# A change to a kernel

A Trainium2 kernel in raw Bass. Each change is traced through the code before it is run; then its result is given, and at the end why.

## The inputs

From the reference program:

~~~python
D_MODEL = 1024
BATCH = 1
SEQ = 256
DEPTH = 1
N_BRANCH = 4
BRANCH_W = D_MODEL // 4
HEAD_DIM = 64
POOL_WINDOWS = (2, 4, 8, 16)
POOL_GROUP = BRANCH_W // len(POOL_WINDOWS)
FOX_HEADS = BRANCH_W // HEAD_DIM
DSA_HEADS = BRANCH_W // HEAD_DIM
IDX_HEADS = 4
IDX_DIM = 64
DSA_TOPK = 256
CONV_W = 31
CONV_CH = BRANCH_W
N_GROUPS = 4
EXPERTS_PER_GROUP = 4
N_EXPERTS = N_GROUPS * EXPERTS_PER_GROUP
TOP_K_INNER = 2
D_FF_EXPERT = D_MODEL // 2
Q_BLOCK = 128
LN_EPS = 1e-5
NEG_INF = -1e30
DEEPNORM_ALPHA = (2.0 * DEPTH) ** 0.25
DEEPNORM_BETA = (8.0 * DEPTH) ** -0.25
SPLIT_SIZES = (
    BRANCH_W,
    FOX_HEADS * HEAD_DIM,
    FOX_HEADS * HEAD_DIM,
    FOX_HEADS * HEAD_DIM,
    FOX_HEADS,
    DSA_HEADS * HEAD_DIM,
    HEAD_DIM,
    HEAD_DIM,
    IDX_HEADS * IDX_DIM,
    IDX_DIM,
    IDX_HEADS,
    2 * CONV_CH,
    N_BRANCH * D_MODEL,
)
P_TOTAL = sum(SPLIT_SIZES)
kernel_name = "hybrid_pool_fox_dsa_conv_hmoe_deepnorm"
def setup_inputs(seed: int = 0) -> dict:
    key = jax.random.key(seed)
    ks = jax.random.split(key, 32)
    L, D = DEPTH, D_MODEL
    f32 = jnp.float32
    nrm = lambda k, shape, s: (jax.random.normal(k, shape, f32) * s)
    return {
        "x": nrm(ks[0], (BATCH, SEQ, D), 1.0),
        "ln_in_g": 1.0 + nrm(ks[1], (D,), 0.05),
        "ln_in_b": nrm(ks[2], (D,), 0.05),
        "w_in": nrm(ks[3], (L, D, P_TOTAL), D ** -0.5),
        "b_forget": 3.0 + nrm(ks[4], (L, FOX_HEADS), 0.5),
        "b_gate": nrm(ks[5], (L, N_BRANCH * D), 0.1),
        "pool_w": nrm(ks[6], (L, len(POOL_WINDOWS), POOL_GROUP, POOL_GROUP), POOL_GROUP ** -0.5),
        "pool_scale": 1.0 + nrm(ks[7], (L, BRANCH_W), 0.1),
        "conv_dw": nrm(ks[8], (L, CONV_W, CONV_CH), CONV_W ** -0.5),
        "conv_b": nrm(ks[9], (L, CONV_CH), 0.02),
        "conv_ln_g": 1.0 + nrm(ks[10], (L, CONV_CH), 0.05),
        "conv_ln_b": nrm(ks[11], (L, CONV_CH), 0.05),
        "w_branch": nrm(ks[12], (L, N_BRANCH, BRANCH_W, D), BRANCH_W ** -0.5),
        "w_out": nrm(ks[13], (L, D, D), D ** -0.5 * DEEPNORM_BETA),
        "ln1_g": 1.0 + nrm(ks[14], (L, D), 0.05),
        "ln1_b": nrm(ks[15], (L, D), 0.05),
        "router_g": nrm(ks[16], (L, D, N_GROUPS), D ** -0.5),
        "router_g_b": nrm(ks[17], (L, N_GROUPS), 0.01),
        "router_e": nrm(ks[18], (L, D, N_EXPERTS), D ** -0.5),
        "router_e_b": nrm(ks[19], (L, N_EXPERTS), 0.01),
        "expert_w_gate": nrm(ks[20], (L, N_EXPERTS, D, D_FF_EXPERT), D ** -0.5),
        "expert_w_up": nrm(ks[21], (L, N_EXPERTS, D, D_FF_EXPERT), D ** -0.5),
        "expert_w_down": nrm(ks[22], (L, N_EXPERTS, D_FF_EXPERT, D), D_FF_EXPERT ** -0.5 * DEEPNORM_BETA),
        "ln2_g": 1.0 + nrm(ks[23], (L, D), 0.05),
        "ln2_b": nrm(ks[24], (L, D), 0.05),
    }
def setup_inputs(seed=0):
    import zlib
    import numpy as np
    out = dict(_drawn_inputs(seed))
    spreads = {}
    factors = {'b_forget': 37.096,
     'b_gate': 3.403,
     'conv_b': 5.38,
     'conv_ln_g': 3.383,
     'conv_ln_b': 5.323,
     'router_g_b': 24.32,
     'router_e_b': 24.201}
    for name, (base, spread) in spreads.items():
        noise = np.random.default_rng([zlib.crc32(name.encode()), seed]).standard_normal(out[name].shape)
        drawn = base * np.exp(spread * noise) if base else spread * noise
        out[name] = __import__('jax').numpy.asarray(drawn.astype(out[name].dtype))
    for name, factor in factors.items():
        out[name] = (out[name] * factor).astype(out[name].dtype)
    return out
~~~

## The kernel

This version passes the check below. Parts that the changes do not touch are left out, as marked.

~~~python
import concourse.bass as bass
from concourse import mybir
from contextlib import ExitStack
def hybrid_trunk_kernel(nc: bass.Bass, a: dict, out: bass.AP):
    F32 = mybir.dt.float32
    I32 = mybir.dt.int32
    ALU = mybir.AluOpType
    ACT = mybir.ActivationFunctionType
    AX = mybir.AxisListType
    P = 128
    T, D = a["x"].shape[1], a["x"].shape[2]
    TB = T // P
    KC = D // P
# ... lines 14 to 21 left out
    NG = a["router_g"].shape[2]
    NE = a["router_e"].shape[2]
# ... lines 24 to 36 left out
    ALPHA = 2.0 ** 0.25
# ... lines 38 to 54 left out
    vec_src, ROW, at = [], {}, 0
# ... lines 56 to 64 left out
        ROW[name] = at
        vec_src.append((at, src))
        at += src.shape[0]
    NROW = at
    NIN = 2 * KC
    ctx = ExitStack()
    with ctx:
        def sb(name, shape, dt=F32):
            return ctx.enter_context(nc.sbuf_tensor(name, shape, dt))
        def sem(name):
            return ctx.enter_context(nc.semaphore(name))
        SLOTS = 6
        RING = 8
        with ExitStack() as rooms:
            rounded = [rooms.enter_context(nc.sbuf_tensor(f"rounded{i}", [P, KC * HALF], mybir.dt.float32r))
# ... lines 80 to 85 left out
        def early(part, shape, rows=P):
            n = 1
            for d in shape:
                n *= d
            at = place[part]
            place[part] += n
            assert place[part] <= (1 if part == 0 else 2) * KC * HALF
            v = (xflat if part == 3 else gflat)[0:rows, at:at + n]
            if len(shape) == 2:
                v = v.rearrange("p (a b) -> p a b", b=shape[1])
            if len(shape) == 3:
                v = v.rearrange("p (a b c) -> p a b c", b=shape[1], c=shape[2])
            return v
        hT = sb("hT", [P, KC, T])
        lnp = sb("lnp", [P, 2, D])
        work = sb("work", [P, TB, D])
        ln1p = sb("ln1p", [P, 2, D])
        hn = sb("hn", [P, TB, D])
        vrows = early(0, [P], NROW)
        NGATE = NB * KC
        grows = early(0, [P], NGATE)
        vcol = sb("vcol", [P, NROW + NGATE])
        ident = sb("ident", [P, P])
        tri = sb("tri", [P, 3 * P])
        lflat = ln1p[:, :, :].rearrange("p a n -> p (a n)")
        causal = lflat[:, 0:T]
        dist = lflat[:, T:2 * T]
        disti = early(0, [T]).bitcast(I32)
        rcnt = early(3, [2, T])
        slot_no = sb("slot_no", [P, CAP])
        desc4 = sb("desc4", [P, NG])
# ... lines 117 to 122 stand in the diff
        dqT = early(3, [2, T])
        dkT = early(3, [T])
        fqT = early(0, [2, T])
        fkT = early(1, [2, T])
        fv = early(1, [TB, BW])
        misc = sb("misc", [P, TB, DH + 2 * NH])
        wflat = work[:, :, :].rearrange("p a n -> p (a n)")
        poolv, *pooled = [wflat[:, i * 2 * (PADP + T):(i + 1) * 2 * (PADP + T)]
                          .rearrange("p (c t) -> p c t", c=2) for i in range(3)]
        glu = early(3, [2, T])
        hpad = early(3, [2, PADC + T])
        convy = early(3, [2, T])
        poolT = early(3, [2, T])
        convT = hT[:, 2 * (NB - 1):2 * NB, :]
        fs = sb("fs", [P, 6, TB, NH])
        lsb = early(0, [TB, NH, P])
        cq = sb("cq", [P, TB, NH])
        fbias0 = early(1, [NH, P])
        fbias1 = early(1, [NH, T])
        rel = early(0, [NH, T])
        score = [sb(f"score{b}", [P, (b + 1) * P]) for b in range(TB)]
        top8 = sb("top8", [P, 8])
        logit = [lflat[:, 2 * T:D].rearrange("p (h k) -> p h k", h=NH), early(3, [NH, T])]
        alibi = lflat[:, D:2 * D].rearrange("p (h k) -> p h k", h=NH)
        probT = early(3, [2, NH * P])
# ... lines 148 to 160 stand in the diff
        silu_g = early(2, [DFF])
        assert place[2] <= KC * HALF
        moe_r = rounded[RING + 1]
        moe_at = [0]
        def moe_rounded(n):
            moe_at[0] += n
            return moe_r[:, moe_at[0] - n:moe_at[0]]
        disp = moe_rounded(TB * 4 * CAP).rearrange("p (t e s) -> p t e s", t=TB, e=4)
        comb = moe_rounded(2 * TB * P).rearrange("p (i n) -> p i n", i=2)
        yhi = moe_rounded(D)
        ylo = moe_rounded(D)
        place[2] = KC * HALF + moe_at[0]
        hexp = early(2, [DFF])
        hexT = early(2, [FC * P])
        MERGED_IN = (2, 3, 0, 7)
        h1lo = rounded[RING + 2][:, 0:TB * D].rearrange("p (t n) -> p t n", t=TB)
        h1hi = rounded[RING + 2][:, TB * D:2 * TB * D].rearrange("p (t n) -> p t n", t=TB)
        def by_rows(t):
            return work[:, t, :].rearrange("p (j q i) -> p j i q", i=4, q=P)
        def part_rows(part, t):
            return part[:, t, :].rearrange("p (j i q) -> p j i q", i=4, q=P)
        npass_f = sb("npass_f", [P, 8])
        npass_i = sb("npass_i", [P, 1], I32)
        acc = hn
        bank = ctx.enter_context(nc.psum_tensor("bank", [P, 8, HALF], F32))
# ... lines 186 to 191 left out
        s_small = sem("small_params_loaded")
        s_slot = [sem(f"slot{i}_loaded") for i in range(RING)]
        s_lnp = sem("ln_params_loaded")
# ... lines 195 to 234 left out
        s_lg = sem("logits_ready")
# ... lines 236 to 249 left out
        s_cbr = sem("convolution_branch_ready")
        s_up = sem("branch_projected")
        s_mixp = sem("branch_gated")
        s_mix = sem("branch_merged")
# ... lines 254 to 268 stand in the diff
        s_rank = sem("ranks_in_psum")
        s_tot = sem("expert_totals_in_psum")
        s_tab = sem("tables_ready")
# ... lines 272 to 278 stand in the diff
        m_xga = sem("first_or_third_gathered_chunks_out")
        m_xgd = sem("second_or_fourth_gathered_chunks_out")
        m_g0 = sem("expert_gate_first_chunks_used")
        m_g = sem("expert_gate_in_psum")
# ... lines 283 to 294 left out
        m_ylo = sem("expert_output_rest_rounded")
        m_c = sem("combined_in_psum")
        m_acc = sem("residual_sum_begun_or_added_to")
        s_dch = sem("vector_chain")
# ... lines 299 to 356 left out
        def _(sp):
            for t in range(TB):
                sp.dma_start(work[:, t, :], x_v[:, t, :]).then_inc(s_x[t], 16)
# ... lines 360 to 395 left out
            sp.dma_start(ln1p[:, 0, :], a["ln1_g"][0].partition_broadcast(P)).then_inc(s_lnp, 16)
            sp.dma_start(ln1p[:, 1, :], a["ln1_b"][0].partition_broadcast(P)).then_inc(s_lnp, 16)
# ... lines 398 to 403 left out
            def load_pairs(body, half, first):
                for n in range(first, BODY * 6):
                    before, bpart = divmod(n - RING + BODY * 6, 6)
                    sp.wait_ge(PART_USED[bpart], body * BODY + before - BODY + 1)
                    load_part(sp, half * BODY * 6 + n)
            load_pairs(0, 0, RING)
            load_pairs(1, 1, 0)
            sp.wait_ge(s_np, 1)
            npass = sp.value_load(npass_i[0:1, 0:1], min_val=1, max_val=PASSES)
            with sp.If(npass > 1):
# ... lines 414 to 420 stand in the diff
            sp.dma_start(out_v[:, 0, 0:HALF], work[:, 0, 0:HALF]).then_inc(s_out, 16)
            sp.wait_ge(s_fin, 3)
            sp.dma_start(out_v[:, 1, 0:HALF], work[:, 1, 0:HALF]).then_inc(s_out, 16)
            sp.wait_ge(s_out, 16 * 4)
        @block.gpsimd
        def _(pool):
            n = [0]
            def link(ins):
                n[0] += 1
                ins.then_inc(s_pch, 1)
                pool.wait_ge(s_pch, n[0])
            link(pool.memset(ident[:, :], 0.0))
            pool.affine_select(out=ident[:, :], in_=ident[:, :], compare_op=ALU.not_equal, fill=1.0, base=0,
# ... lines 434 to 442 left out
            link(pool.memset(tri[:, :], 1.0))
            link(pool.affine_select(out=tri[:, :], in_=tri[:, :], compare_op=ALU.is_ge, fill=0.0,
                                    base=-P, pattern=[[1, 3 * P]], channel_multiplier=-1))
            link(pool.iota(disti[:, :], [[1, T]], base=1, channel_multiplier=0))
            for g, w in enumerate(WINDOWS):
# ... lines 448 to 452 left out
            link(pool.iota(disti[:, 0:NG], [[-1, NG]], base=NG, channel_multiplier=0))
            link(pool.tensor_copy(desc4[:, :], disti[:, 0:NG]))
            pool.memset(hpad[:, :, 0:PADC], 0.0).then_inc(s_const, 1)
            def affine(t, dst, lnp, done):
                link(pool.tensor_tensor(dst[:, t, :], work[:, t, :], lnp[:, 0, :], ALU.mult))
                pool.tensor_tensor(dst[:, t, :], dst[:, t, :], lnp[:, 1, :], ALU.add).then_inc(done, 1)
            pw = a["pool_w"][0]
            for g in range(4):
                pool.dma_start(poolw[DH * (g % 2):DH * (g % 2) + DH, g // 2, :], pw[g]).then_inc(s_small, 16)
            pool.dma_start(rbias[:, 0:NG], a["router_g_b"][0].partition_broadcast(P)).then_inc(s_small, 16)
            pool.dma_start(rbias[:, NG:NG + NE], a["router_e_b"][0].partition_broadcast(P)).then_inc(s_small, 16)
# ... lines 464 to 469 stand in the diff
                affine(t, hn, lnp, s_hn)
            pool.wait_ge(s_xT, TB)
            pool.wait_ge(s_hn, TB)
# ... lines 473 to 475 left out
            for name in ("s_val", "s_conv"):
                for q in range(4):
                    c = slice(q * QUARTER, (q + 1) * QUARTER)
# ... lines 479 to 491 stand in the diff
            def root(t):
                nln[0] += 1
                act.wait_ge(s_var, nln[0])
                act.activation(mv[:, t, 3:4], mv[:, t, 2:3], ACT.Sqrt).then_inc(s_std, 1)
            def turned_rows(t, turned, bk, gain, bias, done, k0=0):
                act.wait_ge(turned, t + 1)
                for k in range(k0, k0 + KC // 2):
                    c = k - k0
                    last = act.activation(hT[:, k, t * P:(t + 1) * P],
                                          bank[:, bk + 2 * t + k0 // (KC // 2), c * P:(c + 1) * P],
                                          ACT.Identity, bias=vcol[:, ROW[bias] + k:ROW[bias] + k + 1],
                                          scale=vcol[:, ROW[gain] + k:ROW[gain] + k + 1])
                last.then_inc(done, 1)
# ... lines 505 to 510 left out
            for t in range(TB):
                turned_rows(t, s_xT, 0, "ln_in_g", "ln_in_b", s_hTa)
            loaded(act, "s_idx")
            act.dma_start(lnp[:, 0, :], a["ln_in_g"].partition_broadcast(P)).then_inc(s_lnp, 16)
            act.dma_start(lnp[:, 1, :], a["ln_in_b"].partition_broadcast(P)).then_inc(s_lnp, 16)
# ... lines 516 to 526 left out
            act.activation(iqT[:, :, :], u, ACT.Copy).then_inc(s_uout["iq"], 1)
# ... lines 528 to 534 left out
            act.activation(hT_part[0], hT[:, :, :], ACT.Copy).then_inc(s_hThi, 1)
# ... lines 536 to 545 left out
            act.activation(misc[:, :, :], u[:, :, 0:DH + 2 * NH], ACT.Copy).then_inc(s_uout["misc"], 1)
            relu(0)
            act.wait_ge(s_ls, 1)
            act.activation(fs[:, 2], fs[:, 1], ACT.Exp, scale=-1.0).then_inc(s_lsa, 1)
            u = unit("dq")
            act.activation(dqT[:, :, :], u, ACT.Copy, scale=SCALE).then_inc(s_uout["dq"], 1)
# ... lines 552 to 566 left out
            act.activation(fqT[:, :, :], u, ACT.Copy, scale=SCALE).then_inc(s_uout["fq"], 1)
            u = unit("fk")
            act.activation(fkT[:, :, :], u, ACT.Copy).then_inc(s_uout["fk"], 1)
            unit_rounded("s_conv", 6)
            u = unit("fv")
            act.activation(fv[:, :, :], u, ACT.Copy).then_inc(s_uout["fv"], 1)
            def exps(i):
                b = i % TB
                n = (b + 1) * P
                act.wait_ge(s_lg, i + 1)
                for hh in range(NH):
                    last = act.activation(logit[b][:, hh, 0:n], logit[b][:, hh, 0:n], ACT.Exp,
                                          bias=smx[:, i // TB, b, 0, hh:hh + 1],
# ... lines 580 to 582 left out
            def turned(kc):
# ... lines 584 to 589 left out
                act.activation(probT[:, kc, :], bank[:, 6, :], ACT.Copy).then_inc(s_pTo, 1)
            def branch(i):
                act.wait_ge(s_pv, 2 * (i + 1))
                act.wait_ge(s_hn, TB)
                act.activation(br_part[0][:, 1 + i], bank[:, 7, :].rearrange("p (j t) -> p j t", j=2),
                               ACT.Copy).then_inc(s_att, 1)
# ... lines 596 to 612 left out
            act.activation(poolv[:, :, PADP:PADP + T], u, ACT.Copy).then_inc(s_uout["pool"], 1)
# ... lines 614 to 657 left out
            act.activation(br_part[0][:, 0], poolT, ACT.Copy).then_inc(s_poolo, 1)
# ... lines 659 to 673 left out
            for c in range(2):
                last = act.activation(convT[:, c, :], bank[:, 7, c * T:(c + 1) * T], ACT.Silu,
                                      bias=vcol[:, ROW["conv_ln_b"] + c:ROW["conv_ln_b"] + c + 1],
                                      scale=vcol[:, ROW["conv_ln_g"] + c:ROW["conv_ln_g"] + c + 1])
# ... lines 678 to 680 left out
            act.wait_ge(s_lg, 2 * TB)
# ... lines 682 to 685 left out
            def merged_rounded(c):
                act.wait_ge(s_mix, c + 1)
                act.activation(merged_part(c, 0), gated(c)[:, 0, :], ACT.Copy).then_inc(s_mTo, 1)
            def w_out_rounded(q):
                for j in range(2):
                    c = slice(q * QUARTER, (q + 1) * QUARTER)
                    loaded(act, f"wo{j}")
                    act.activation(rounded[WO_PART[j][0]][:, c], ring[:, SLOT[f"wo{j}"], c], ACT.Copy)\
                        .then_inc(s_wohi, 1)
            for c in range(KC):
                merged_rounded(c)
# ... lines 697 to 717 stand in the diff
            gathered(1).then_inc(m_xgd, 1)
            act.wait_ge(s_np, 1)
            npass = act.value_load(npass_i[0:1, 0:1], min_val=1, max_val=PASSES)
            with act.Fori(0, act.snap(npass * (PAIRS // BODY))) as body:
                for j in range(BODY):
# ... lines 723 to 730 left out
                    act.activation(hexT[:, :], bank[:, 4, :], ACT.Copy).then_inc(m_hTo, 1)
                    act.wait_ge(m_y0, it + 1)
                    act.activation(yhi[:, 0:HALF], bank[:, 5, :], ACT.Copy).then_inc(m_yhi, 1)
# ... lines 734 to 737 left out
                    act.activation(yhi[:, HALF:D], bank[:, 6, :], ACT.Copy).then_inc(m_yhi, 1)
            root(0)
            root(1)
            for t in range(TB):
                act.wait_ge(s_fin, 2 * t + 2)
                act.dma_start(out_v[:, t, HALF:D], work[:, t, HALF:D]).then_inc(s_out, 16)
        @block.tensor
        def _(pe):
# ... lines 746 to 751 left out
            pe.transpose(bank[:, 4, 0:NIN], vrows[0:NIN, :], ident[0:NIN, 0:NIN]).then_inc(s_vT, 1)
            def turn_rows(ready, bk, done):
                for t in range(TB):
                    pe.wait_ge(ready, t + 1)
                    for k in range(KC):
                        c = k % (KC // 2)
                        last = pe.transpose(bank[:, bk + 2 * t + k // (KC // 2), c * P:(c + 1) * P],
                                            work[:, t, k * P:(k + 1) * P], ident[:, :])
                    last.then_inc(done, 1)
# ... lines 761 to 841 left out
            pe.transpose(bank[:, 7, NROW:NROW + NGATE], grows[:, :], ident[0:NGATE, 0:NGATE]).then_inc(s_vT, 1)
# ... lines 843 to 860 left out
            pe.wait_ge(s_lg, 1)
# ... lines 862 to 924 left out
            pe.wait_ge(s_lg, 2)
# ... lines 926 to 931 left out
            pe.wait_ge(s_lg, 3)
# ... lines 933 to 935 left out
            turn(3, 0)
            gate(5, 0)
            turn(3, 1)
# ... lines 939 to 945 stand in the diff
                last = pe.matmul(bank[r, 2 + g % 2, (g // 2) * T:(g // 2 + 1) * T], poolw[r, g // 2, :],
                                 pooled[0][r, g // 2, PADP:PADP + T], start=True, stop=True)
            last.then_inc(s_poolmm, 1)
# ... lines 949 to 952 left out
            for t in range(TB):
                for c in range(2):
                    last = pe.transpose(bank[:, 6, t * T + c * P:t * T + (c + 1) * P],
# ... lines 956 to 961 stand in the diff
                for t in range(TB):
                    last = pe.transpose(bank[:, 7, c * T + t * P:c * T + (t + 1) * P],
                                        glu[:, t, c * P:(c + 1) * P], ident[:, :])
# ... lines 965 to 968 left out
            def up(c):
# ... lines 970 to 974 left out
                if c >= 2:
                    pe.wait_ge(s_mixp, c - 1)
# ... lines 977 to 994 left out
            def out_part(c, t):
                for j in range(2):
                    w = [rounded_slot(i) for i in WO_PART[j]]
                    pe.wait_ge(s_mTlo, c + 1)
                    pe.wait_ge(s_wolo, c // 2 * 2 + j + 1)
                    for mpart, wpart in PRODUCTS:
                        last = pe.matmul(bank[:, 4 + 2 * t + j, :], merged_part(c, mpart)[:, t * P:(t + 1) * P],
                                         w[wpart][:, c, :], start=(c == 0 and mpart == wpart),
                                         stop=(c == KC - 1 and mpart == 1))
                    if c == KC - 1:
                        last.then_inc(s_o, 1)
                if (c, t) == (3, 1):
# ... lines 1007 to 1032 stand in the diff
            o = bank[:, 1, 0:TB * NE]
            pe.matmul(o[:, 0:TB * NE], tri[:, P:2 * P], mask.rearrange("p t e -> p (t e)"),
                      start=True, stop=False)
            pe.matmul(o[:, NE:2 * NE], tri[:, 2 * P:3 * P], mask[:, 0, :], start=False, stop=True)\
                .then_inc(s_rank, 1)
            pe.matmul(bank[:, 7, 0:NE], tri[:, 2 * P:3 * P], mask[:, 0, :], start=True, stop=False)
            pe.matmul(bank[:, 7, 0:NE], tri[:, 2 * P:3 * P], mask[:, 1, :], start=False, stop=True)\
                .then_inc(s_tot, 1)
            def gather(b):
                for k in (2 * b, 2 * b + 1):
                    for t in range(TB):
                        for part in (h1hi, h1lo):
                            last = pe.matmul(bank[:, 2 + b % 2, (k % 2) * 2 * P:(k % 2 + 1) * 2 * P],
                                             part[:, t, k * P:(k + 1) * P],
                                             disp[:, t].rearrange("p e s -> p (e s)"),
                                             start=(t == 0 and part is h1hi), stop=(t == TB - 1 and part is h1lo))
                last.then_inc(m_xg, 1)
            def merge(before, half):
                for t in range(TB):
                    for part in (yhi, ylo):
                        last = pe.matmul(bank[:, MERGED_IN[2 * half + t], :], comb[:, before % 2, t * P:(t + 1) * P],
                                         part[:, half * HALF:(half + 1) * HALF], start=(part is yhi),
                                         stop=(part is ylo))
                    last.then_inc(m_c, 1)
            pe.wait_ge(m_disp, 1)
            pe.wait_ge(s_h1hi, TB)
# ... lines 1059 to 1063 left out
            with pe.Fori(0, pe.snap(npass * (PAIRS // BODY))) as body:
                for j in range(BODY):
# ... lines 1066 to 1074 left out
                    pe.wait_ge(m_acc, it * 4 + 2)
                    for part in range(4):
                        if part == 1:
                            if j % 2 == 0:
                                pe.wait_ge(m_xga, group * 2 + 1)
                                gather(2)
                                pe.wait_ge(m_xgd, group * 2 + 1)
                                gather(3)
                            pe.wait_ge(m_wcur, it + 1)
                            for t in range(TB):
                                pe.transpose(bank[:, 7, t * P:(t + 1) * P], own[:, t].rearrange("p e s -> p (e s)"),
                                             ident[:, :])
# ... lines 1087 to 1093 left out
                        for k in range(FC):
                            if part < 2 and k % 2 == 0:
                                pe.wait_ge((m_xga, m_xgd)[k // 2], group * 2 + 1 + part)
                            for e in range(2):
                                c = P * (j % 2) + CAP * e
                                last = pe.matmul(bank[CAP * e:CAP * e + CAP, part // 2, :],
                                                 xg[:, FC * h + k, c:c + CAP],
                                                 w[:, e, k * HALF:(k + 1) * HALF],
# ... lines 1102 to 1108 stand in the diff
                    hexp_rows = hexp[:, :].rearrange("p (j q i) -> p j i q", i=2, q=P)
                    for f in range(FC):
                        last = pe.transpose(bank[:, 4, f * P:(f + 1) * P], hexp_rows[:, f // 2, f % 2, :],
                                            ident[:, :])
                    last.then_inc(m_hT, 1)
                    pe.wait_ge(m_silu, it + 1)
                    pe.wait_ge(m_ylo, it * 2 + 2)
                    merge(j + 1, 1)
                    def down(half, part):
                        w = weights(4 + part)
                        for f in (2 * part, 2 * part + 1):
                            for e in range(2):
                                last = pe.matmul(bank[CAP * e:CAP * e + CAP, 5 + half, :],
                                                 hexT[:, f * P + CAP * e:f * P + CAP * e + CAP],
                                                 w[:, e, f % 2 * D + half * HALF:f % 2 * D + (half + 1) * HALF],
# ... lines 1124 to 1129 left out
                    if j % 2:
                        pe.wait_ge(m_disp, group + 2)
                        pe.wait_ge(m_acc, it * 4 + 4)
# ... lines 1133 to 1136 left out
            pe.wait_ge(m_acc, pairs * 4 + 2)
            pe.wait_ge(m_xga, pairs + 1)
            pe.wait_ge(m_xgd, pairs + 1)
            for half in range(2):
                pe.wait_ge(m_ylo, pairs * 2 + half + 1)
                merge(BODY + 1, half)
        @block.vector
        def _(dve):
# ... lines 1145 to 1149 left out
            def link(ins):
                dve.wait_ge(s_dch, chain(ins))
# ... lines 1152 to 1154 left out
            def row_var(t, parts):
                link(dve.bn_aggr(mv[:, t, 0:2], stats[:, t, 0:parts, :]))
                dve.tensor_scalar(mv[:, t, 2:3], mv[:, t, 1:2], EPS, None, ALU.add).then_inc(s_var, 1)
# ... lines 1158 to 1168 left out
            def normalise(t, src, dst):
                return dve.tensor_scalar(dst, src, mv[:, t, 0:1], mv[:, t, 4:5], ALU.subtract, ALU.mult)
# ... lines 1171 to 1173 left out
            for t in range(TB):
                inverse_std(t)
                normalise(t, work[:, t, :], work[:, t, :]).then_inc(s_z, 1)
            dve.wait_ge(s_vT, 1)
            dve.tensor_copy(vcol[:, 0:NIN], bank[:, 4, 0:NIN]).then_inc(s_vcol, 1)
            dve.wait_ge(s_vcol, 1)
            def turned_rows(t, turned, bk, gain, bias, done):
                dve.wait_ge(turned, t + 1)
                for k in range(KC // 2, KC):
                    c = k - KC // 2
                    last = dve.tensor_scalar(hT[:, k, t * P:(t + 1) * P],
                                             bank[:, bk + 2 * t + 1, c * P:(c + 1) * P],
                                             vcol[:, ROW[gain] + k:ROW[gain] + k + 1],
                                             vcol[:, ROW[bias] + k:ROW[bias] + k + 1], ALU.mult, ALU.add)
                last.then_inc(done, 1)
# ... lines 1189 to 1191 left out
            dve.tensor_tensor(hT_part[1], hT[:, :, :], hT_part[0], ALU.subtract).then_inc(s_hTlo, 1)
# ... lines 1193 to 1205 left out
            dve.tensor_scalar(fs[:, 3], fs[:, 2], 1.0, None, ALU.add).then_inc(s_ls, 1)
# ... lines 1207 to 1245 left out
            dve.tensor_copy(vcol[:, NIN:NROW + NGATE], bank[:, 7, NIN:NROW + NGATE]).then_inc(s_vcol, 1)
# ... lines 1247 to 1251 left out
            dve.scalar_tensor_tensor(out=fbias1[:, :, :], in0=pair_bank(0), scalar=-1.0,
                                     in1=causal[:, :].unsqueeze(1).broadcast_to([P, NH, T]),
                                     op0=ALU.mult, op1=ALU.add).then_inc(s_cumo, 1)
            dve.wait_ge(s_cumo, 1)
            def negmax(i):
                b = i % TB
                dve.tensor_reduce(smx[:, i // TB, b, 0, :], logit[b][:, :, :], AX.X, ALU.max,
                                  negate=True).then_inc(s_lg, 1)
# ... lines 1260 to 1321 left out
            dve.tensor_tensor(hpad[:, :, PADC:PADC + T], bank[:, 3, :].rearrange("p (c t) -> p c t", c=2),
                              glu[:, :, :], ALU.mult).then_inc(s_uout["conva"], 1)
# ... lines 1324 to 1346 left out
            for g, w in enumerate(WINDOWS):
                dst = pooled[g % 2]
                j0 = g // 2
                link(dve.tensor_tensor(dst[:, j0:2, PADP:], src[:, j0:2, PADP:],
                                       src[:, j0:2, PADP - w // 2:PADP + T - w // 2], ALU.add))
                r = slice(DH * (g % 2), DH * (g % 2) + DH)
                link(dve.tensor_tensor(pmean[r, g // 2, :], dst[r, g // 2, PADP:], rcnt[r, g // 2, :], ALU.mult))
# ... lines 1354 to 1362 left out
            split_branch(0, poolT)
# ... lines 1364 to 1368 left out
            for t in range(TB):
                last = normalise(t, bank[:, 6, t * T:(t + 1) * T], glu[:, t, :])
            last.then_inc(s_cz, 1)
            def branch_weights_rest(dq, q):
                c = slice(q * QUARTER, (q + 1) * QUARTER)
# ... lines 1374 to 1381 stand in the diff
                c = slice(q * QUARTER, (q + 1) * QUARTER)
                dve.wait_ge(s_wohi, 2 * q + j + 1)
                dve.tensor_tensor(rounded[SLOT[f"wo{j}"]][:, c], ring[:, SLOT[f"wo{j}"], c],
                                  rounded[WO_PART[j][0]][:, c], ALU.subtract).then_inc(s_wolo, 1)
# ... lines 1386 to 1389 left out
            for c in range(KC):
# ... lines 1391 to 1395 left out
                dve.tensor_tensor(g, bank[:, at:at + 2, :].rearrange("p a (n t) -> p (a n) t", n=2), g,
                                  ALU.mult).then_inc(s_mixp, 1)
                if c:
                    merged_rest(c - 1)
                dve.wait_ge(s_mixp, c + 1)
                link(dve.tensor_tensor(g[:, 0:2], g[:, 0:2], g[:, 2:4], ALU.add))
                dve.tensor_tensor(g[:, 0], g[:, 0], g[:, 1], ALU.add).then_inc(s_mix, 1)
# ... lines 1403 to 1408 left out
            for q in (2, 3):
                for j in range(2):
                    out_weights_rest(j, q)
# ... lines 1412 to 1440 stand in the diff
            order = desc4[:, :].unsqueeze(1).broadcast_to([P, rows, EPG])
            def first_max(v, val, hot, s):
                link(dve.tensor_reduce(val, v, AX.X, ALU.max))
                link(dve.tensor_tensor(s, v, val.unsqueeze(2).broadcast_to([P, rows, EPG]), ALU.is_equal))
                link(dve.tensor_tensor(s, s, order, ALU.mult))
                link(dve.tensor_reduce(rv[:, 2, :], s, AX.X, ALU.max))
                link(dve.tensor_tensor(hot, s, rv[:, 2, :].unsqueeze(2).broadcast_to([P, rows, EPG]),
                                       ALU.is_equal))
            quads = [rq[:, i, :].rearrange("p (r j) -> p r j", j=EPG) for i in range(5)]
            v1 = lg.rearrange("p t (r j) -> p (t r) j", j=EPG)
# ... lines 1451 to 1454 left out
            link(dve.scalar_tensor_tensor(out=v2, in0=hot1, scalar=TAKEN, in1=v1, op0=ALU.mult, op1=ALU.add))
            first_max(v2, rv[:, 1, :], hot2, s4)
            hotg4 = hot1.rearrange("p (t r) j -> p t r j", t=TB)[:, :, 0, :].unsqueeze(3)\
                .broadcast_to([P, TB, NG, EPG])
            link(dve.tensor_tensor(chosen, hot1, hot2, ALU.add))
            dve.tensor_tensor(R[12].rearrange("p t (g j) -> p t g j", g=NG), hotg4, by_group(chosen),
                              ALU.mult).then_inc(s_mask, 1)
            top = rv[:, :, :].rearrange("p i (t r) -> p i t r", t=TB)
            link(dve.tensor_tensor(R[7][:, :, 0:NG], lg[:, :, 0:NG],
                                   top[:, 0, :, 0:1].broadcast_to([P, TB, NG]), ALU.subtract))
            dve.tensor_tensor(R[7][:, :, NG:NG + NR], top[:, 1], top[:, 0], ALU.subtract).then_inc(s_re, 1)
# ... lines 1466 to 1470 left out
            def dispatch(group):
# ... lines 1472 to 1475 left out
                last.then_inc(m_disp, 1)
# ... lines 1477 to 1497 left out
            link(dve.tensor_reduce(R[10][:, :, 0], R[8][:, :, 0:NG], AX.X, ALU.add))
            link(dve.tensor_scalar(R[10][:, :, 1:NR], e2, 1.0, None, ALU.add))
            link(dve.reciprocal(R[10][:, :, 0:NR], R[10][:, :, 0:NR]))
            link(dve.tensor_tensor(R[9][:, :, 0:NG], R[10][:, :, 1:NR],
                                   R[10][:, :, 0:1].broadcast_to([P, TB, NG]), ALU.mult))
            link(dve.tensor_tensor(R[9][:, :, NG:2 * NG], R[9][:, :, 0:NG], e2, ALU.mult))
            for hot, c in ((hot1, 0), (hot2, NG)):
                link(dve.tensor_tensor(by_group(hot), by_group(hot), R[9][:, :, c:c + NG].unsqueeze(3)
                                       .broadcast_to([P, TB, NG, EPG]), ALU.mult))
            link(dve.tensor_tensor(by_group(hot1), by_group(hot1), by_group(hot2), ALU.add))
            link(dve.tensor_tensor(R[13].rearrange("p t (g j) -> p t g j", g=NG), hotg4, by_group(hot1),
                                   ALU.mult))
# ... lines 1510 to 1517 left out
            dve.memset(wpair[:, PASSES * PAIRS], 0.0)
            for q in range(1, PASSES):
                pass_ranks(q)
# ... lines 1521 to 1528 stand in the diff
                return dve.tensor_tensor(o, o, bank[:, MERGED_IN[i], :], ALU.add)
            dve.wait_ge(s_np, 1)
            npass = dve.value_load(npass_i[0:1, 0:1], min_val=1, max_val=PASSES)
            with dve.Fori(0, dve.snap(npass * (PAIRS // BODY))) as body:
                for j in range(BODY):
# ... lines 1534 to 1539 left out
                    dve.tensor_copy(comb[:, j % 2, :], bank[:, 7, 0:TB * P])
# ... lines 1541 to 1543 left out
                        dispatch(group + 1)
                    dve.wait_ge(m_cTo, it + 1)
                    dve.wait_ge(m_u, it + 1)
                    dve.wait_ge(m_silu, it + 1)
# ... lines 1548 to 1553 stand in the diff
                    dve.wait_ge(m_wcur, it + 1)
                    pair_weights(it + 1)
                    for half in range(2):
                        dve.wait_ge(m_yhi, it * 2 + half + 1)
                        c = slice(half * HALF, (half + 1) * HALF)
                        dve.tensor_tensor(ylo[:, c], bank[:, 5 + half, :], yhi[:, c], ALU.subtract)\
                            .then_inc(m_ylo, 1)
                        if j % 2 and half == 0:
# ... lines 1562 to 1564 left out
            dve.wait_ge(m_acc, pairs * 4 + 2)
            dve.wait_ge(s_lnp, 96)
            for i in range(4):
                half, t = divmod(i, 2)
                dve.wait_ge(m_c, pairs * 4 + i + 1)
                link(merged(i))
                half_stats(t, acc[:, t, half * HALF:(half + 1) * HALF], half)
                if half:
                    row_var(t, 2)
            def scaled(t, c):
                link(dve.scalar_tensor_tensor(out=work[:, t, c], in0=acc[:, t, c], scalar=mv[:, t, 0:1],
                                              in1=ln1p[:, 0, c], op0=ALU.subtract, op1=ALU.mult))
                dve.scalar_tensor_tensor(out=work[:, t, c], in0=work[:, t, c], scalar=mv[:, t, 4:5],
                                         in1=ln1p[:, 1, c], op0=ALU.mult, op1=ALU.add).then_inc(s_fin, 1)
# ... lines 1579 to 1602 left out
~~~

## The check

Each version is built for the chip and then run in the instruction-level simulator with its race detector on. The run must end, and the outputs must be finite and agree with the reference within bounds. A version can fail by a data race, a semaphore race, a deadlock, NaN or inf, wrong values, a read of memory that it has not written, or a refusal by the build. The simulator fills memory that was never written with NaN and refuses most reads of bytes that still belong to an earlier tile.

## Change 1, to the kernel above

~~~diff
--- before.py
+++ after.py
@@ -117,6 +117,9 @@
         bforget = sb("bforget", [P, NH])
         rbias = sb("rbias", [P, NG + NE])
         rw = sb("rw", [P, KC, NG + NE])
+        rsum = sb("rsum", [P, 2, NG + NE])
+        rterm = sb("rterm", [P, 2, NG + NE])
+        gx = sb("gx", [P, 2, KC])
         poolw = sb("poolw", [P, 2, DH])
         iqT = early(0, [2, T])
         ikT = early(0, [T])
@@ -148,13 +151,14 @@
         smx = sb("smx", [P, 2, TB, 3, NH])
         stats = sb("stats", [P, TB, 2, 6])
         mv = sb("mv", [P, TB, 6])
-        lgT = early(2, [T])
+        lgq = early(2, [TB, NG + NE])
         lg = early(2, [TB, NG + NE])
         xg = early(2, [KC, 2 * P])
         rt = early(2, [16, TB, NE])
         rq = early(2, [5, TB * (NG + NE)])
         rv = early(2, [3, TB * (NG + 1)])
         rankp = early(2, [PASSES * GROUPS + 1, TB, 4])
+        yT = xg
         wpair = early(2, [PASSES * PAIRS + 1, TB, 2])
         wcur = early(2, [TB, 2])
         wslot = early(2, [1])
@@ -254,15 +258,17 @@
         s_mTo = sem("merged_rounded")
         s_ohalf = sem("first_half_of_w_out_used")
         s_o = sem("output_projected")
-        s_y1 = sem("residual_added")
+        s_rsum = sem("router_columns_summed")
+        s_rones = sem("router_sums_spread_in_psum")
+        s_rterm = sem("router_terms_ready")
+        s_y1 = sem("residual_half_added")
+        s_yT = sem("residual_half_turned")
+        s_yTo = sem("residual_half_turned_out")
+        s_nmr = sem("layer1_scale_and_shift_ready")
+        s_rt = sem("router_products_in_psum")
         s_z1 = sem("layer1_normalised")
-        s_zT = sem("layer1_turned")
-        s_h1Ta = sem("layer1_turned_by_scalar")
-        s_h1Td = sem("layer1_turned_by_vector")
-        s_h1 = sem("layer1_output_ready")
-        s_rtT = sem("router_logits_by_channel_in_psum")
-        s_rtTo = sem("router_logits_by_channel_out")
-        s_rt = sem("router_logits_in_psum")
+        s_acc = sem("scaled_layer1_output_ready")
+        s_lnA = sem("layer1_params_scaled")
         s_re = sem("router_exp_argument")
         s_rex = sem("router_exp_done")
         s_mask = sem("expert_mask_ready")
@@ -272,7 +278,6 @@
         s_np = sem("passes_known")
         s_h1hi = sem("layer1_output_rounded")
         s_h1lo = sem("layer1_output_rest_rounded")
-        m_zero = sem("first_merge_operands_cleared")
         m_disp = sem("dispatch_ready")
         m_wcur = sem("pair_weights_copied")
         m_xg = sem("tokens_gathered")
@@ -414,7 +419,7 @@
                 with sp.Fori(1, npass) as again:
                     for half in range(2):
                         load_pairs(sp.snap(again * 2 + half), half, 0)
-            sp.wait_ge(s_h1, TB)
+            sp.wait_ge(s_acc, TB)
             sp.dma_start(ln1p[:, 0, :], a["ln2_g"][0].partition_broadcast(P)).then_inc(s_lnp, 16)
             sp.dma_start(ln1p[:, 1, :], a["ln2_b"][0].partition_broadcast(P)).then_inc(s_lnp, 16)
             sp.wait_ge(s_fin, 1)
@@ -464,6 +469,9 @@
             pool.dma_start(rw[:, :, 0:NG], a["router_g"][0].rearrange("(k p) n -> p k n", p=P)).then_inc(s_small, 16)
             pool.dma_start(rw[:, :, NG:NG + NE], a["router_e"][0].rearrange("(k p) n -> p k n", p=P))\
                 .then_inc(s_small, 16)
+            for i, name in enumerate(("ln1_g", "ln1_b")):
+                pool.dma_start(gx[:, i, :].rearrange("p (h i) -> p h i", h=2),
+                               a[name][0].rearrange("(h p i) -> p h i", p=P, i=4)).then_inc(s_small, 16)
             pool.wait_ge(s_lnp, 32)
             for t in range(TB):
                 pool.wait_ge(s_z, t + 1)
@@ -479,13 +487,13 @@
                     pool.wait_ge(s_whi[name], q + 1)
                     pool.tensor_tensor(rounded[SLOT[name]][:, c], ring[:, SLOT[name], c],
                                        rounded[ROUNDED_AT[name]][:, c], ALU.subtract).then_inc(s_wlo[name], 1)
-            pool.wait_ge(s_lnp, 64)
+            pool.wait_ge(m_disp, 1)
+            pool.memset(comb[:, 1, :].bitcast(F32), 0.0).then_inc(m_acc, 2)
+            pool.memset(moe_r[:, moe_at[0] - 2 * D:moe_at[0]].bitcast(F32), 0.0).then_inc(m_ylo, 2)
+            pool.wait_ge(s_lnA, 1)
             for t in range(TB):
-                pool.wait_ge(s_zT, t + 1)
-                affine(t, work, ln1p, s_h1)
-            pool.wait_ge(m_disp, 1)
-            pool.memset(comb[:, 1, :].bitcast(F32), 0.0).then_inc(m_zero, 1)
-            pool.memset(moe_r[:, moe_at[0] - 2 * D:moe_at[0]].bitcast(F32), 0.0).then_inc(m_ylo, 2)
+                pool.wait_ge(s_z1, t + 1)
+                affine(t, acc, ln1p, s_acc)
         @block.scalar
         def _(act):
             nln = [0]
@@ -697,21 +705,35 @@
                 if 3 <= c < 7:
                     act.wait_ge(*USED["wb0"])
                     w_out_rounded(c - 3)
+            act.wait_ge(s_lnp, 64)
+            act.activation(lflat, lflat, ACT.Copy, scale=ALPHA).then_inc(s_lnA, 1)
+            def turned_out(t, half):
+                act.wait_ge(s_yT, 2 * t + half + 1)
+                act.activation(yT[:, 4 * half:4 * half + 4, t * P:(t + 1) * P],
+                               bank[:, 2 * t + half, :].rearrange("p (k t) -> p k t", t=P), ACT.Copy)\
+                    .then_inc(s_yTo, 1)
+            def layer1(t):
+                act.wait_ge(s_nmr, t + 1)
+                act.wait_ge(s_yTo, 2 * t + 2)
+                act.activation(work[:, t, :], work[:, t, :], ACT.Identity, bias=mv[:, t, 5:6], scale=mv[:, t, 4:5])\
+                    .then_inc(s_z1, 1)
+                act.wait_ge(s_z1, t + 1)
+                act.activation(part_rows(h1hi, t), by_rows(t), ACT.Copy).then_inc(s_h1hi, 1)
+            turned_out(0, 0)
+            turned_out(0, 1)
             root(0)
-            turned_rows(0, s_zT, 0, "ln1_g", "ln1_b", s_h1Ta)
+            layer1(0)
+            turned_out(1, 0)
+            turned_out(1, 1)
             root(1)
-            turned_rows(0, s_zT, 0, "ln1_g", "ln1_b", s_h1Ta, KC // 2)
-            turned_rows(1, s_zT, 0, "ln1_g", "ln1_b", s_h1Ta)
-            for t in range(TB):
-                act.wait_ge(s_h1, t + 1)
-                act.activation(part_rows(h1hi, t), by_rows(t), ACT.Copy).then_inc(s_h1hi, 1)
-            for t in range(TB):
-                act.activation(acc[:, t, :], work[:, t, :], ACT.Copy, scale=ALPHA).then_inc(m_acc, 1)
+            layer1(1)
             act.wait_ge(s_re, 1)
             act.activation(rt[:, 8, :, 0:2 * NG + 1], rt[:, 7, :, 0:2 * NG + 1], ACT.Exp).then_inc(s_rex, 1)
             def gathered(b):
-                return act.activation(xg[:, 2 * b:2 * b + 2, :].rearrange("p k s -> p (k s)"),
-                                      bank[:, 2 + b % 2, :], ACT.Copy)
+                for k in (2 * b, 2 * b + 1):
+                    last = act.activation(xg[:, k, :], bank[:, 2 + b % 2, (k % 2) * 2 * P:(k % 2 + 1) * 2 * P],
+                                          ACT.Identity, bias=gx[:, 1, k:k + 1], scale=gx[:, 0, k:k + 1])
+                return last
             act.wait_ge(m_xg, 1)
             gathered(0).then_inc(m_xga, 1)
             act.wait_ge(m_xg, 2)
@@ -939,7 +961,7 @@
             gate(5, 1)
             weigh(3, dsa_v)
             pe.wait_ge(s_poolin, 1)
-            pe.wait_ge(s_small, 16 * 8)
+            pe.wait_ge(s_small, 16 * 10)
             pe.wait_ge(s_uout["conva"], 1)
             for g in range(4):
                 r = slice(DH * (g % 2), DH * (g % 2) + DH)
@@ -956,6 +978,10 @@
                                         convy[:, c, t * P:(t + 1) * P], ident[:, :])
             last.then_inc(s_cT, 1)
             gate(7, 0)
+            pe.wait_ge(s_rsum, 1)
+            pe.wait_ge(s_lg, 4)
+            pe.matmul(bank[:, 5, 0:2 * (NG + NE)], tri[:, 2 * P:3 * P], rsum[:, :, :].rearrange("p a n -> p (a n)"),
+                      start=True, stop=True).then_inc(s_rones, 1)
             pe.wait_ge(s_cz, 1)
             pe.wait_ge(s_brlo, 2)
             for c in range(2):
@@ -1007,26 +1033,36 @@
                     last.then_inc(s_ohalf, 1)
             for c in range(KC):
                 up(c)
+            pe.wait_ge(s_rterm, 1)
             for c in range(4):
                 for t in range(TB):
                     out_part(c, t)
-            for t in range(TB):
-                for c in range(4, KC):
-                    out_part(c, t)
-            turn_rows(s_z1, 0, s_zT)
-            for t in range(TB):
-                pe.wait_ge(s_h1Ta, t + 2)
-                if t:
-                    pe.wait_ge(s_h1Td, 1)
+            def turn_half(t, half):
+                pe.wait_ge(s_y1, 2 * t + half + 1)
+                for k in range(4 * half, 4 * half + 4):
+                    last = pe.transpose(bank[:, 2 * t + half, k % 4 * P:(k % 4 + 1) * P],
+                                        work[:, t, k * P:(k + 1) * P], ident[:, :])
+                last.then_inc(s_yT, 1)
+            def route(t):
                 for k in range(KC):
-                    last = pe.matmul(bank[0:NG + NE, 4 + t, 0:P], rw[:, k, :], hT[:, k, t * P:(t + 1) * P],
+                    if k % 4 == 0:
+                        pe.wait_ge(s_yTo, 2 * t + k // 4 + 1)
+                    last = pe.matmul(bank[:, 4 + t, 0:NG + NE], yT[:, k, t * P:(t + 1) * P], rw[:, k, :],
                                      start=(k == 0), stop=(k == KC - 1))
-                last.then_inc(s_rtT, 1)
-            for t in range(TB):
-                pe.wait_ge(s_rtTo, t + 1)
-                last = pe.transpose(bank[:, 6, t * 32:t * 32 + NG + NE], lgT[0:NG + NE, t * P:(t + 1) * P],
-                                    ident[0:NG + NE, 0:NG + NE])
-            last.then_inc(s_rt, 1)
+                last.then_inc(s_rt, 1)
+            for c in range(4, KC):
+                out_part(c, 0)
+            for c in range(4, 6):
+                out_part(c, 1)
+            pe.wait_ge(s_mixp, KC)
+            turn_half(0, 0)
+            turn_half(0, 1)
+            for c in range(6, KC):
+                out_part(c, 1)
+            turn_half(1, 0)
+            route(0)
+            turn_half(1, 1)
+            route(1)
             stay_warm(7, 24)
             pe.wait_ge(s_mask, 1)
             mask = rt[:, 12, :, :]
@@ -1102,7 +1138,6 @@
                                                  start=(h == 0 and k == 0), stop=(h == 1 and k == FC - 1))
                         last.then_inc(PART_USED[part], 1)
                     pe.wait_ge(m_cTo, it + 1)
-                    pe.wait_ge(m_zero, 1)
                     pe.wait_ge(m_ylo, it * 2 + 1)
                     merge(j + 1, 0)
                     pe.wait_ge(m_h, it + 1)
@@ -1374,8 +1409,19 @@
                 dve.wait_ge(s_wbhi, (NB - 1) * dq + q + 1)
                 dve.tensor_tensor(rounded[SLOT[f"wb{dq}"]][:, c], ring[:, SLOT[f"wb{dq}"], c],
                                   rounded[WB_PART[dq][0]][:, c], ALU.subtract).then_inc(s_wblo[dq], 1)
+            g1, b1 = (vcol[:, ROW[n]:ROW[n] + KC].unsqueeze(2).broadcast_to([P, KC, NG + NE]) for n in ("ln1_g", "ln1_b"))
+            rb1 = poolT[:, :, :].rearrange("p c t -> p (c t)")[:, 0:KC * (NG + NE)].rearrange("p (k n) -> p k n", k=KC)
+            dve.wait_ge(s_small, 16 * 10)
+            link(dve.tensor_tensor(rb1, rw[:, :, :], b1, ALU.mult))
+            link(dve.tensor_tensor(rw[:, :, :], rw[:, :, :], g1, ALU.mult))
+            dve.tensor_reduce(rsum[:, 0, :], rw[:, :, :].rearrange("p k n -> p n k"), AX.X, ALU.add)
+            dve.tensor_reduce(rsum[:, 1, :], rb1.rearrange("p k n -> p n k"), AX.X, ALU.add).then_inc(s_rsum, 1)
             for q in range(NB - 1):
                 branch_weights_rest(0, q)
+            dve.wait_ge(s_rones, 1)
+            dve.tensor_copy(rterm[:, 0, :], bank[:, 5, 0:NG + NE])
+            dve.tensor_tensor(rterm[:, 1, :], bank[:, 5, NG + NE:2 * (NG + NE)], rbias[:, :], ALU.add)\
+                .then_inc(s_rterm, 1)
             for q in range(2):
                 branch_weights_rest(1, q)
             def out_weights_rest(j, q):
@@ -1412,29 +1458,33 @@
             def residual(t, j):
                 dve.wait_ge(s_o, 2 * t + j + 1)
                 c = slice(j * HALF, (j + 1) * HALF)
-                link(dve.scalar_tensor_tensor(out=work[:, t, c], in0=hn[:, t, c], scalar=ALPHA,
-                                              in1=bank[:, 4 + 2 * t + j, :], op0=ALU.mult, op1=ALU.add))
+                dve.scalar_tensor_tensor(out=work[:, t, c], in0=hn[:, t, c], scalar=ALPHA,
+                                         in1=bank[:, 4 + 2 * t + j, :], op0=ALU.mult, op1=ALU.add)\
+                    .then_inc(s_y1, 1)
+            dve.wait_ge(s_rterm, 1)
             for t in range(TB):
+                residual(t, 0)
+                residual(t, 1)
                 for j in range(2):
-                    residual(t, j)
+                    dve.wait_ge(s_y1, 2 * t + j + 1)
                     half_stats(t, work[:, t, j * HALF:(j + 1) * HALF], j)
                 row_var(t, 2)
                 inverse_std(t)
-                normalise(t, work[:, t, :], work[:, t, :]).then_inc(s_z1, 1)
-            turned_rows(1, s_zT, 0, "ln1_g", "ln1_b", s_h1Td)
-            for t in range(TB):
-                dve.wait_ge(s_rtT, t + 1)
-                dve.tensor_copy(lgT[0:NG + NE, t * P:(t + 1) * P], bank[0:NG + NE, 4 + t, 0:P]).then_inc(s_rtTo, 1)
+                dve.scalar_tensor_tensor(out=mv[:, t, 5:6], in0=mv[:, t, 0:1], scalar=-1.0, in1=mv[:, t, 4:5],
+                                         op0=ALU.mult, op1=ALU.mult).then_inc(s_nmr, 1)
+                dve.wait_ge(s_nmr, t + 1)
+                link(dve.scalar_tensor_tensor(out=lgq[:, t, :], in0=rterm[:, 0, :], scalar=mv[:, t, 5:6],
+                                              in1=rterm[:, 1, :], op0=ALU.mult, op1=ALU.add))
             def layer1_rest(t):
                 dve.wait_ge(s_h1hi, t + 1)
                 dve.tensor_tensor(part_rows(h1lo, t), by_rows(t), part_rows(h1hi, t), ALU.subtract)\
                     .then_inc(s_h1lo, 1)
-            dve.wait_ge(s_rtT, TB)
             layer1_rest(0)
-            dve.wait_ge(s_rt, 1)
+            for t in range(TB):
+                dve.wait_ge(s_rt, t + 1)
+                link(dve.scalar_tensor_tensor(out=lg[:, t, :], in0=bank[:, 4 + t, 0:NG + NE],
+                                              scalar=mv[:, t, 4:5], in1=lgq[:, t, :], op0=ALU.mult, op1=ALU.add))
             R = [rt[:, i] for i in range(16)]
-            link(dve.tensor_tensor(lg, bank[:, 6, 0:TB * 32].rearrange("p (t n) -> p t n", t=TB)[:, :, 0:NG + NE],
-                                   rbias[:, :].unsqueeze(1).broadcast_to([P, TB, NG + NE]), ALU.add))
             assert NG == EPG
             NR = NG + 1
             rows = TB * NR
@@ -1521,8 +1571,10 @@
                 last = pass_weights(q)
             link(last)
             def gathered(b):
-                dve.tensor_copy(xg[:, 2 * b:2 * b + 2, :].rearrange("p k s -> p (k s)"), bank[:, 3, :])\
-                    .then_inc(m_xgd, 1)
+                for k in (2 * b, 2 * b + 1):
+                    last = dve.tensor_scalar(xg[:, k, :], bank[:, 3, (k % 2) * 2 * P:(k % 2 + 1) * 2 * P],
+                                             gx[:, 0, k:k + 1], gx[:, 1, k:k + 1], ALU.mult, ALU.add)
+                last.then_inc(m_xgd, 1)
             def merged(i):
                 half, t = divmod(i, 2)
                 o = acc[:, t, half * HALF:(half + 1) * HALF]
@@ -1548,6 +1600,7 @@
                     dve.scalar_tensor_tensor(out=hexp[:, :], in0=silu_g[:, :], scalar=wslot[:, 0:1],
                                              in1=bank[:, 1, :], op0=ALU.mult, op1=ALU.mult).then_inc(m_h, 1)
                     dve.wait_ge(m_acc, it * 4 + 2)
+                    dve.wait_ge(s_acc, TB)
                     for i in range(4):
                         dve.wait_ge(m_c, it * 4 + i + 1)
                         merged(i).then_inc(m_acc, 1)
~~~

### Trace

1. Hunks in order.
- New SBUF `rsum`, `rterm`, `gx`.
- `lgT` becomes `lgq`; `yT` aliases `xg`.
- New semaphores `s_rsum` to `s_lnA`; `s_zT`, `s_h1*`, `s_rt*T*` and `m_zero` go.
- SP loads ln2 into `ln1p` after `s_acc` instead of `s_h1`.
- Pool: two DMAs into `gx` on `s_small`.
- Pool: the memsets come first, the `comb` memset gives `m_acc` +2; `affine` now writes `acc`.
- ACT: scales `lflat`; `turned_out` (banks 0-3 to `yT`); `layer1`; `gathered` gains `gx` scale and bias.
- PE: `s_small` 160; ones-matmul into bank 5; wait `s_rterm`; `turn_half`, `route` (banks 4, 5); `m_zero` wait removed.
- DVE: `rb1` in `poolT`, `rw` scaled in place, `rsum`, `rterm`; `residual` on `s_y1`; `mv[:, t, 5:6]`, `lgq`, `lg`; `gathered` with `gx`; wait `s_acc`.

2. `s_small`. Printed Pool DMAs: 4 + 2 + 2 + 2 = 10, so 160. The old constant 128 equals the old 8, so the count agrees, and PE and DVE both wait for the full total. ACT reads `gx` after `m_xg`, which follows PE's wait. The `gx` DMA has a contiguous last run of 4 elements on both sides.

3. Layout of `gx`. `part_rows` stores channel `j*512 + q*4 + i` at position `j*512 + i*128 + q`. Chunk k = 4j + i on partition q therefore holds channel `h*512 + p*4 + i`, which is `"(h p i) -> p h i"`. Gain and bias match, for example k = 5, p = 3 gives channel 525 on both sides. Empty slots of `xg` now hold the bias instead of 0, which is finite.

4. Router algebra. `route` yields y·(g·rw). `lg` = rstd·that + (−mean·rstd)·Σ(g·rw) + Σ(b·rw) + `rbias`. `tri` after the select keeps columns with c − 128 − p ≥ 0, so `tri[:, 2P:3P]` is all ones and the matmul spreads the partition sums, 40 columns. `g1` uses `vcol` rows in the `(k p)` order of `rw`. The formula is right. `acc` = z·(αg) + αb also equals the old α·h1.

5. DVE neighbours in the new block. The in-place `rw` product follows a `link`. Both reduces follow a `link`, write disjoint halves, and `s_rsum` sits on the second, on a FIFO queue. `rb1` overwrites 160 columns of `poolT`; `split_branch(0, poolT)` is the last earlier DVE reader and its waits are left out. `lgq` reads `mv[:, t, 5:6]` only after `dve.wait_ge(s_nmr, t + 1)`, which the Trainium skill, VectorE: DVE Perf Modes, requires for a same-engine read after write. `rterm` is covered by `dve.wait_ge(s_rterm, 1)`. Each new DVE instruction has at most one PSUM input.

6. Bank 5, ones-matmul. It follows `s_rsum` and `s_lg` ≥ 4; DVE reads after `s_rones`; `out_part` (banks 4-7) waits `s_rterm`. Whether `gate` or `up` use bank 5 in between is in lines left out.

7. Could `s_rsum` deadlock? PE waits for it before `s_cz`; DVE raises `s_cz` before `s_rsum`, and `s_cz` needs `s_cT`, which PE raises earlier. No cycle is visible.

8. Banks 0-3 and `yT`. `turn_half(t, half)` waits `s_y1` = 1, 2, 3, 4 and writes banks 0, 1, 2, 3 once each after `s_mixp` ≥ 8; ACT reads each after `s_yT` = 1..4. `gather` rewrites banks 2, 3 after `route(1)` waited `s_yTo` ≥ 4. `gathered` overwrites `xg` after `m_xg`, on matmuls behind `route`, and matmuls complete in order.

9. Banks 4, 5 in `route`. `route(0)` writes bank 4, last read by `residual(0, 0)`; `s_y1` ≥ 1 was waited. `route(1)` writes bank 5, read by `residual(0, 1)` (`s_y1` ≥ 2) and it does not touch bank 4, which DVE reads after `s_rt` ≥ 1. `stay_warm(7, 24)` follows `turn_half(1, 1)`, whose wait of 4 covers the read of bank 7.

10. `work`. `layer1(t)` normalises in place after `s_nmr` (stats read, linked earlier) and `s_yTo` ≥ 2t+2 (transposes done). Pool reads after `s_z1`; DVE reads after `s_h1hi`. Nobody else writes `work` until `scaled`, which follows the loop's `s_acc` wait. Pool overwrites `hn` after `s_z1`, downstream of `s_y1`.

11. Deadlock across ACT, DVE, PE. PE: `turn_half(0, *)` needs `s_o` 1, 2, already issued. ACT `root(0)` needs `s_var`, from DVE after `s_y1`; `layer1(0)` needs `s_nmr` 1. DVE's t = 1 needs `s_o` 3, 4, issued after `turn_half(0, 1)`. Pool waits `m_disp` 1, raised by `dispatch` before the loop, then raises `s_acc`, first waited inside the loop. SP waits `s_acc` after its expert loads, and `s_lnp` ≥ 96 is waited only after DVE's loop. No cycle.

12. `s_lnp` ≥ 64 on ACT. Can the ln2 loads help reach 64? They follow `s_acc`, which follows `s_lnA`, which follows this wait, so they cannot. The ln1 loads must follow Pool's wait of 32, or the two loads that it counts, by a left-out line that the version before the change needed equally. The scale of `lflat` comes after those loads, so after the `logit[0]`, `alibi` uses that gate them. ln2 loads wait `s_acc` = 2, after Pool's last read of `ln1p`.

13. `m_acc` and the removed `m_zero`. The memset adds 2 at once, where ACT gave 1 + 1. Trip 0: PE and DVE wait 2, met only by the memset, since DVE's own increments follow its wait. Trip 1 waits 6 = 2 + 4. PE's wait of `it * 4 + 2` precedes `merge(j + 1, 0)`, so `comb[:, 1]` is cleared in time. The first `merged` used to rely on `m_acc` for `acc`; `dve.wait_ge(s_acc, TB)` now carries that. Does DVE's write of `comb[:, 1]` at j = 1 follow the memset? DVE passed `m_acc` ≥ 2 in trip 0.

14. Waits lost with the old `m_acc` meaning. PE in trip 0 writes bank 7 and banks 0, 1 after it; their last readers are `turned_out` (covered by `s_yTo`) and the rank and total readers, whose waits are left out. Increments by 2 from a compute instruction already exist on `m_ylo`, with waits for 1 and 2 met by that one instruction.

15. Aliasing of `yT`. The `early(2)` region is `gflat`, now written from `s_yT` ≥ 1, earlier than `xg` was. The offsets shift: `lgq` takes 40 columns instead of 256. What occupied those bytes before (a ring or rounded slot) is defined in lines left out. If it is a weight slot of `out_part`, chunks 6, 7 of t = 1 are issued after `turn_half(0, 1)` and would be unordered with `turned_out(0, *)`. If it is the gate buffer, `s_mTlo` ≥ 8 in `out_part(7, 0)` covers `merged_rest` and, through its `s_mTo` wait, `merged_rounded(7)` on ACT, which is behind `s_mix` ≥ 8. `lgq[:, 0]` is likewise written after `s_o` ≥ 2 and, through the `s_std` of ACT's `root(0)`, after `s_yT` ≥ 2. The printed lines show no conflict.

16. Pool neighbours. `affine(0)` ends with an unlinked add into `acc[:, 0]`; `affine(1)` writes `acc[:, 1]`, disjoint. The memsets touch `moe_r` only, behind `m_disp`.

17. Weighing. No printed line shows a certain fault. The riskiest new access is the early write of `yT` into the shared `xg` bytes; `act.wait_ge(s_yT, 2 * t + half + 1)` closes it against everything up to `out_part(5, 1)`, and `s_yTo` and `m_xg` close its later reuse. Next come `rb1` over `poolT` and bank 5. A failure would most likely be a data race; the forecast is a pass.

Verdict before the run: it passes the check (chance of passing: 60 in 100).

### Result

The version passed the check. It also gave the right result on a Trainium2 chip.

## Why change 1 passed

A near version failed with a data race:

~~~text
PsumBankConflict: PSUM bank conflict (core 0): DVE READ(bank) and the earlier PE WRITE(bank) both use PSUM bank 4, partitions 0-31, and nothing orders them: the earlier instruction is PE instruction #1575 and engine DVE is only synchronized with PE instructions through #1567.
Prior Instruction I-2735 :  PE Matmult out=[dt.float32@bank_set+2080:[[4096, 128], [1, 20]]] in=[dt.float32@rw_set+140:[[160, 128], [1, 20]], dt.float32@gates_set+2000:[[8192, 128], [1, 128]]] start_tensor_calc=False stop_tensor_calc=True tile_size=(128, 128) tile_position=(0, 0)  update:S[router_products_in_psum]++1
[cut]
~~~

From that version to this one:

~~~diff
--- before.py
+++ after.py
@@ -1048,5 +1048,5 @@
                     if k % 4 == 0:
                         pe.wait_ge(s_yTo, 2 * t + k // 4 + 1)
-                    last = pe.matmul(bank[:, 4, t * 32:t * 32 + NG + NE], yT[:, k, t * P:(t + 1) * P], rw[:, k, :],
+                    last = pe.matmul(bank[:, 4 + t, 0:NG + NE], yT[:, k, t * P:(t + 1) * P], rw[:, k, :],
                                      start=(k == 0), stop=(k == KC - 1))
                 last.then_inc(s_rt, 1)
@@ -1483,5 +1483,5 @@
             for t in range(TB):
                 dve.wait_ge(s_rt, t + 1)
-                link(dve.scalar_tensor_tensor(out=lg[:, t, :], in0=bank[:, 4, t * 32:t * 32 + NG + NE],
+                link(dve.scalar_tensor_tensor(out=lg[:, t, :], in0=bank[:, 4 + t, 0:NG + NE],
                                               scalar=mv[:, t, 4:5], in1=lgq[:, t, :], op0=ALU.mult, op1=ALU.add))
             R = [rt[:, i] for i in range(16)]
~~~

The tightest place is the PSUM placement of the router products. PE runs `route(0)`, `turn_half(1, 1)`, `route(1)`. DVE reads block t after `dve.wait_ge(s_rt, t + 1)`, so for t = 0 that wait covers PE only through `route(0)`, and nothing orders the read against `route(1)`.

The rule, from the Trainium skill, PSUM — Partial Sum Buffer: two engines on one bank and quadrant collide even at disjoint columns. `bank[:, 4 + t, 0:NG + NE]` keeps the pair apart, with block 0 in bank 4 and block 1 in bank 5. The earlier readers of those banks, `residual(0, 0)` and `residual(0, 1)`, are covered by the `s_y1` waits in `turn_half`.

The near version wrote `bank[:, 4, t * 32:t * 32 + NG + NE]`. In its message the PE write has offset 2080 = 4·512 + 32, so bank 4, column 32, t = 1. Its `rw` offset 140 = 7·20 gives k = 7, the last matmul of `route(1)`, #1575. DVE is synchronized through #1567, eight PE instructions earlier, so just before the eight matmuls of `route(1)`. By count that is the last transpose of `turn_half(1, 1)`, which follows `route(0)` on PE. The DVE instruction is cut from the message; it is likely the `lg` read for t = 0, columns 0 to 19. No chip run of the near version is shown; the skill page reports wrong reads for such collisions.

The trace in hindsight. Step 1 is false in one detail: `s_h1*` does not all go, since `s_h1hi` and `s_h1lo` stay and only `s_h1`, `s_h1Ta` and `s_h1Td` are removed. Step 9 decided it: `route(1)` writes bank 5 and leaves bank 4, read after `s_rt` ≥ 1, alone. Step 17 ranked the early `yT` write first and did not list this bank pair, which is what broke the near version.

Steps 5, 6, 12, 14 and 15 rested on left-out lines; step 15 guessed between a weight slot and the gate buffer. The near version's message prints the `yT` operand as `gates_set`, which points to the gate buffer. The race detector reported nothing for `yT`, `rb1` over `poolT` or the ones-matmul in bank 5, which settles those doubts for the check; the chip run gave the right result.

To carry over. When a change has PE produce one result per token block and another engine read each block after a per-block semaphore count, check that the next block's matmuls write a different PSUM bank or quadrant, or that PE waits for the read before it issues them, or that the read waits for them too. Disjoint columns of one bank and quadrant do not separate the two engines.
